# A change to a kernel

A Trainium2 kernel in raw Bass. Each change is traced through the code before it is run; then its result is given, and at the end why.

## The inputs

From the reference program:

~~~python
D_MODEL = 1024
BATCH = 1
SEQ = 256
DEPTH = 1
POOL_WINDOWS = (2, 4, 8, 16)
N_POOL_GROUPS = len(POOL_WINDOWS)
POOL_GROUP_DIM = D_MODEL // 8
POOL_WIDTH = N_POOL_GROUPS * POOL_GROUP_DIM
SSD_WIDTH = D_MODEL
SSD_HEAD_DIM = 64
SSD_HEADS = SSD_WIDTH // SSD_HEAD_DIM
SSD_GROUPS = 2
HEADS_PER_GROUP = SSD_HEADS // SSD_GROUPS
SSD_STATE = 128
SSD_CONV = 4
SSD_CHUNK = 128
CONV_DIM = SSD_WIDTH + 2 * SSD_GROUPS * SSD_STATE
MIX_WIDTH = POOL_WIDTH + SSD_WIDTH
IN_PROJ_DIM = POOL_WIDTH + SSD_WIDTH + CONV_DIM + SSD_HEADS
PEER_HEADS = 8
PEER_TOPK = 16
N_KEYS = 128
N_EXPERTS = N_KEYS * N_KEYS
D_KEY = 256
PEER_BLOCK = 128
N_MOD = 6
EPS = 1e-6
CHUNK = 64
LRU_WIDTH = D_MODEL
LRU_HEADS = 8
LRU_HEAD_DIM = LRU_WIDTH // LRU_HEADS
LRU_CONV = 4
LRU_C = 8.0
CONV_WIDTH = D_MODEL
CONV_GROUPS = 8
CONV_K = 3
N_BRANCHES = 2
IN_COLS = 2 * LRU_WIDTH + 3 * CONV_WIDTH + N_BRANCHES * D_MODEL
PEER_NKEYS = 128
PEER_N = PEER_NKEYS * PEER_NKEYS
PEER_DKEY = 256
def setup_inputs(seed=0):
    out = dict(first_inputs(seed))
    for name, value in second_inputs(seed + 1).items():
        if name != "x":
            out[name + "_2"] = value
    return out
def setup_inputs(seed=0):
    import zlib
    import numpy as np
    out = dict(_drawn_inputs(seed))
    spreads = {}
    factors = {'norm_mix': 2.856,
     'norm_ffn': 3.074,
     'pool_b': 3.633,
     'conv_b': 3.037,
     'ssd_norm': 3.465,
     'conv_a_b_2': 2.71,
     'b_a_2': 41.267,
     'b_x_2': 28.609,
     'final_g_2': 23.828,
     'd_skip': 19.202}
    for name, (base, spread) in spreads.items():
        noise = np.random.default_rng([zlib.crc32(name.encode()), seed]).standard_normal(out[name].shape)
        drawn = base * np.exp(spread * noise) if base else spread * noise
        out[name] = __import__('jax').numpy.asarray(drawn.astype(out[name].dtype))
    for name, factor in factors.items():
        out[name] = (out[name] * factor).astype(out[name].dtype)
    return out
~~~

## The kernel

This version passes the check below. Parts that the changes do not touch are left out, as marked.

~~~python
import numpy as np
import concourse.bass as bass
from concourse import mybir
from contextlib import ExitStack
P = 128
D = 1024
KC = D // P
T = 256
# ... lines 9 to 15 stand in the diff
HPG = 8
# ... lines 17 to 20 left out
TAPS_B = 3
PH = 8
LISTS = 2 * PH
# ... lines 24 to 28 left out
RING = 3
BLK = KC * P
LOWEST = -3.0e38
GATE_SCALE = 4096.0
# ... lines 33 to 36 left out
COL = {}
# ... lines 38 to 42 left out
CIDENT, CONES, CMASK, CIOTA = 0, P, 2 * P, 3 * P
NCONST = 4 * P
def decoder_kernel(nc, A, out):
# ... lines 46 to 55 left out
    with ctx:
        def sb(name, shape, dt=fp32):
            return ctx.enter_context(nc.sbuf_tensor(name, shape, dt))
        sems = {}
        def S(name):
            if name not in sems:
# ... lines 62 to 69 stand in the diff
            eng.wait_ge(S("norm_done"), 2 * NORMED.index(tag) + halves)
        def split_ready(eng, tag, halves=2):
            eng.wait_ge(S("h_split"), 2 * SPLITS.index(tag) + halves)
        xT = sb("xT", [P, KC, T])
        h_hi = sb("h_hi", [P, KC, T], fp32r)
        h_lo = sb("h_lo", [P, KC, T], fp32r)
        prm = sb("prm", [P, NCOL])
        cst = sb("cst", [P, NCONST])
        ring = sb("ring", [P, RING, BLK])
# ... lines 79 to 88 left out
        mod = sb("mod", [P, 48])
        cact = sb("cact", [P, 8])
        epsc = sb("epsc", [P, 1])
# ... lines 92 to 97 left out
        ps_all = ctx.enter_context(nc.psum_tensor("ps", [P, 8, 512], fp32))
        PS = [ps_all[:, i, :] for i in range(8)]
# ... lines 100 to 102 left out
        ones = cst[:, CONES:CONES + P]
        mask = cst[:, CMASK:CMASK + P]
        iota = cst[:, CIOTA:CIOTA + P]
        def col(name, i, n=1):
            a = COL[name][0] + i
            return prm[:, a:a + n]
        def region(at, *shape):
            n = int(np.prod(shape))
            v = arena[:, at:at + n]
            if len(shape) == 2:
                return v.rearrange("p (a b) -> p a b", b=shape[1])
            if len(shape) == 3:
                return v.rearrange("p (a b c) -> p a b c", b=shape[1], c=shape[2])
# ... lines 116 to 132 stand in the diff
        xdte = region(2048, D)
# ... lines 134 to 136 left out
        mixT = region(4864, NPOOL + SSD_TILES, T)
        tok = region(12144, 5, HEADS)
        dec = region(8016, 2, T)
# ... lines 140 to 147 stand in the diff
        cand = region(12288, TT, PH, NCAND)
# ... lines 149 to 162 left out
        G = arena[:, :].rearrange("p (i t) -> p i t", t=T)
# ... lines 164 to 187 left out
        ROW_BANKS = (0, 1, 6, 7)
        blocks = []
        def add(label, src, width=BLK, split=None):
            blocks.append((label, src, width, split))
        first = {}
        def mark(label):
            first[label] = len(blocks)
# ... lines 195 to 200 left out
        for j in [*range(12, 24), *range(0, 12)]:
            if j == 0:
                mark("w_dt")
                add("w_in", A["w_dt"], KC * HEADS)
# ... lines 205 to 216 stand in the diff
            return first["w_out"] + W_OUT.index((kind, i))
# ... lines 218 to 256 left out
        for _, _, _, who in blocks:
            split_no.append(n_split)
            n_split += 1 if who else 0
        def slot(n):
            return n % RING
# ... lines 262 to 266 left out
        def wait_parts(eng, n, at=None):
            eng.wait_ge(S(f"low{part_slot(n)}"), more_low(at) + (split_no[n] // RING + 1))
# ... lines 269 to 275 left out
        def make_high(act, m, at=None):
            act.wait_ge(S(f"block_in{slot(m)}"), more_in(at) + 16 * (m // RING + 1))
            if at:
                act.wait_ge(S("block_used"), more(at) + (m - RING + 1))
            elif last_split(m) is not None:
                act.wait_ge(S("block_used"), last_split(m) + 1)
            nc.scalar.activation(ring_hi[:, part_slot(m), :], ring[:, slot(m), :],
                                 ACT.Copy).then_inc(S("high"), 1)
        def make_low(eng, ns, n, at=None):
            eng.wait_ge(S("high"), more(at) + (split_no[n] + 1))
            ns.tensor_tensor(ring_lo[:, part_slot(n), :], ring[:, slot(n), :],
                             ring_hi[:, part_slot(n), :].bitcast(fp32), ALU.subtract)\
                .then_inc(S(f"low{part_slot(n)}"), 1)
        def full(eng, n):
            eng.wait_ge(S(f"block_in{slot(n)}"), 16 * (n // RING + 1))
        block = ctx.enter_context(nc.Block())
        @block.sync
        def _(sp):
            def ada_load(s, k):
                i = ADA_DVE.index(s)
                sp.dma_start(ada_chunks(s, 2 * k, 2), A["w_ada"][s][:, 2 * k * D:2 * (k + 1) * D])\
# ... lines 297 to 303 stand in the diff
            def experts(l):
                def table_load(name, i2, m, at=None):
                    if at:
                        wait_parts(sp, m - RING, at)
# ... lines 308 to 349 left out
                sp.wait_ge(S(f"wf_ready{l}"), PAIRS)
                sp.dma_start(xT[:, :, :], A["x_spill"]).then_inc(S(f"x_back{l}"), 16)
            sp.dma_start(prm[:, :], A["prm"]).then_inc(S("prm_in"), 16)
# ... lines 353 to 365 stand in the diff
                if label == "exp":
# ... lines 367 to 369 left out
                else:
                    load(n, src, width)
                    i = n - first["w_in"] - RING
# ... lines 373 to 379 stand in the diff
                    if n == first["wq0"] + 6 or n == first["wq1"] + 6:
                        l = 0 if n == first["wq0"] + 6 else 1
                        if l == 0:
                            sp.wait_ge(S("w_out_evac"), KC)
# ... lines 384 to 411 stand in the diff
            sp.wait_ge(S("out_done"), 16)
        @block.tensor
        def _(pe):
            mm = nc.tensor.matmul
            def norm_sum(tag, bank=4):
                for c in range(KC):
                    if c % HC == 0:
                        pe.wait_ge(S("sq_ready"), 2 * HALVED.index(tag) + c // HC + 1)
                    last = mm(PS[bank][:, 0:T], ones, sq[:, c, :], start=(c == 0), stop=(c == KC - 1))
                last.then_inc(S("sumsq"), 1)
# ... lines 422 to 430 stand in the diff
                mm(psum, s_lo, m_hi, start=start, stop=False)
                mm(psum, s_hi, m_lo, start=False, stop=False)
                return mm(psum, s_hi, m_hi, start=False, stop=stop)
            def parts(n, a, b):
                return ring_hi[:, part_slot(n), a:b], ring_lo[:, part_slot(n), a:b]
            def split_linear(n, psum, at=None, tag=None, scaled=False, chunk_sem=None, chunk_base=0, half_done=None):
                wait_parts(pe, n, at)
                for c in range(KC):
                    if tag and c % HC == 0:
                        split_ready(pe, tag, c // HC + 1)
                    if chunk_sem:
                        pe.wait_ge(S(chunk_sem), chunk_base + c + 1)
                    move = (xs_hi(c), xs_lo[:, c, :]) if scaled else (h_hi[:, c, :], h_lo[:, c, :])
                    last = product(psum, parts(n, c * P, (c + 1) * P), move, c == 0, c == KC - 1)
# ... lines 445 to 450 stand in the diff
                    last = mm(psum, ring[:, slot(n), c * width:(c + 1) * width], src[:, c, :],
                              start=(c == 0), stop=(c == chunks - 1))
                last.then_inc(S("block_used"), 1)
            pe.wait_ge(S("cst_in"), 16)
            norm_sum("mix")
# ... lines 456 to 462 stand in the diff
            last.then_inc(S("ada_ps"), 1)
            ada(0)
# ... lines 465 to 476 stand in the diff
            for i, (row, c) in enumerate([(2, 0), (2, 1), (4, 0), (4, 1), (5, 0)]):
# ... lines 478 to 480 left out
            pe.wait_ge(S("xbc_ready"), 1)
# ... lines 482 to 487 stand in the diff
                                               xbc[:, (b % 2) * 4 + k, (b // 2) * CH:(b // 2 + 1) * CH], ident)
# ... lines 489 to 506 left out
            def head_rows(h):
                if h >= len(ROW_BANKS):
                    pe.wait_ge(S("dec_ready"), h - len(ROW_BANKS) + 1)
                bank = PS[ROW_BANKS[h % 4]]
# ... lines 511 to 514 left out
                mm(bank[:, T:T + CH], pick_head, dts[:, 4, CH:], start=True, stop=True).then_inc(S("rows_ps"), 1)
            pe.wait_ge(S("xdt_ready"), 4)
            pe.wait_ge(S("w_in_evac"), 25)
# ... lines 518 to 523 stand in the diff
                pe.wait_ge(S("mdec_ready"), h + 1)
                pe.wait_ge(S("cexp_ready"), h + 1)
                if j >= 2 and h % 2 == 0:
                    pe.wait_ge(S("y_evac"), j - 1)
                pair = slice(j * P, (j + 1) * P)
                dst = PS[2 + j % 2][:, (h % 2) * T:(h % 2 + 1) * T]
                mm(dst[:, 0:CH], xdt[:, 0, pair], mdec[:, h % 2, 0:CH], start=True, stop=True)
                mm(dst[:, CH:2 * CH], xdt[:, 1, pair], mdec[:, h % 2, CH:2 * CH], start=True, stop=False)
                mm(dst[:, CH:2 * CH], stT[:, pair], cexp[:, h % 2, :],
# ... lines 533 to 574 stand in the diff
            def square_sum(c, tt, rhs, bank):
                return mm(PS[bank][:, 0:rhs.shape[-1]], sq2[:, c, tt * P:(tt + 1) * P], rhs,
# ... lines 577 to 592 stand in the diff
                    if l == 1 and j == 0:
# ... lines 594 to 739 left out
        def _(act):
            A_ = nc.scalar.activation
            def norm_act(tag, src, sem, vals, bank=4, first_blocks=None):
                for f in range(2):
                    act.wait_ge(S(sem), vals[f])
                    A_(sq[:, f * HC:(f + 1) * HC, :], src[:, f * HC:(f + 1) * HC, :], ACT.Square)\
                        .then_inc(S("sq_ready"), 1)
                if first_blocks is not None:
                    for k in range(RING):
                        make_high(act, first_blocks + k)
                act.wait_ge(S("sumsq"), NORMS.index(tag) + 1)
                A_(rstd, PS[bank][:, 0:T], ACT.Sqrt, bias=epsc[:, 0:1], scale=1.0 / D).then_inc(S("rms"), 1)
# ... lines 752 to 773 left out
            def evac_in(i):
                act.wait_ge(S("block_used"), w_in_block(i) + 1)
                src = PS[i % 3][:, 0:T]
                if i < 12:
                    A_(xbc[:, i, :], src, ACT.Identity, bias=col("conv_b", i),
# ... lines 779 to 785 stand in the diff
                    act.wait_ge(S("block_used"), first["w_dt"] + 1)
                    A_(dts[0:HEADS, 0, :], PS[5][0:HEADS, 0:T], ACT.Identity,
                       bias=prm[0:HEADS, COL["dt_bias"][0]:COL["dt_bias"][0] + 1]).then_inc(S("w_in_evac"), 1)
                    act.wait_ge(S("w_in_evac"), 13)
                    A_(dts[0:HEADS, 1, :], dts[0:HEADS, 0, :], ACT.Abs).then_inc(S("dt_abs"), 1)
# ... lines 791 to 802 left out
                if i == 16:
                    act.wait_ge(S("conv_ready"), 1)
                    A_(xbc[:, :, :], xbc[:, :, :], ACT.Silu).then_inc(S("xbc_ready"), 1)
                if i == 17:
# ... lines 807 to 812 stand in the diff
                    A_(btok[:, :, :], PS[7][:, 2 * P:4 * P].rearrange("p (g n) -> p g n", g=2), ACT.Copy)\
# ... lines 814 to 822 left out
            act.wait_ge(S("st_ps"), 1)
# ... lines 824 to 829 stand in the diff
                    act.wait_ge(S("cexp_ready"), h - 1)
                    act.wait_ge(S("mdec_ready"), h - 1)
                rows = PS[ROW_BANKS[h % 4]]
                A_(ecs[:, h % 2, :], rows[:, T:T + CH], ACT.Exp).then_inc(S("ecs_ready"), 1)
                for c in range(NCH):
# ... lines 835 to 857 stand in the diff
                        A_(qT[:, j, :], PS[j % 4][:, 0:T], ACT.Copy).then_inc(S("q_evac0"), 1)
                    elif j == 1:
                        act.wait_ge(S("root_ms"), 2)
                        A_(roots[:, :, 0:1], roots[:, :, 0:1], ACT.Sqrt).then_inc(S("root_ready"), 1)
# ... lines 862 to 1017 left out
        def _(dve):
            v = nc.vector
            counts = {}
            def link(ins, signal="dve_chain", by=1):
                counts[signal] = counts.get(signal, 0) + by
                ins.then_inc(S(signal), by)
                dve.wait_ge(S(signal), counts[signal])
            TTn, TS, STT = v.tensor_tensor, v.tensor_scalar, v.scalar_tensor_tensor
            def norm_dve(tag, src, dst, scale, shift=None):
                dve.wait_ge(S("rms"), NORMS.index(tag) + 1)
                link(v.reciprocal(rstd, rstd))
                for f in range(2):
                    half = range(f * HC, (f + 1) * HC)
                    for c in half:
                        last = STT(dst[:, c, :], src[:, c, :], scale(c), rstd, ALU.mult, ALU.mult)
                    if shift is not None:
                        link(last)
                        for c in half:
                            last = TS(dst[:, c, :], dst[:, c, :], shift(c), None, ALU.add)
                    link(last, "norm_done")
# ... lines 1038 to 1043 left out
            def ada_chunk(s, c):
                i = ADA_DVE.index(s)
# ... lines 1046 to 1052 stand in the diff
                else:
# ... lines 1054 to 1073 stand in the diff
            TTn(gain[:, :], final_gain, col("norm1", 0, KC), ALU.mult)
# ... lines 1075 to 1087 left out
            for c in range(4, KC):
                ada_chunk(0, c)
# ... lines 1090 to 1102 stand in the diff
                for k in range(TAPS - 1):
# ... lines 1104 to 1132 left out
                                            dts[H16, 3, c * CH:(c + 1) * CH], 0.0, ALU.mult, ALU.add)
# ... lines 1134 to 1139 stand in the diff
            v.tensor_copy(tok[:, 0:2, :], tok_ps[:, 0:2 * HEADS].rearrange("p (a h) -> p a h", a=2))
            TS(tok[:, 2:4, :], tok_ps[:, 2 * HEADS:4 * HEADS].rearrange("p (a h) -> p a h", a=2), -1.0, None, ALU.mult)
            link(v.tensor_copy(tok[:, 4, :], tok_ps[:, 4 * HEADS:5 * HEADS]), "tok_ready")
            for b in range(4):
# ... lines 1144 to 1147 left out
                           tok[:, c, hf * HPG:(hf + 1) * HPG][:, :, None].to_broadcast([P, HPG, HD]), ALU.mult)
# ... lines 1149 to 1154 stand in the diff
                dve.wait_ge(S("y_ps"), 2 * j + 2)
# ... lines 1156 to 1163 left out
            for h in range(HEADS):
# ... lines 1165 to 1170 left out
                dve.wait_ge(S("dec_ready"), h + 1)
# ... lines 1172 to 1198 stand in the diff
            def top16(src, src2, vals, idx, rows, each, pace):
# ... lines 1200 to 1218 left out
            def ffn0_low(c):
                dve.wait_ge(S("part_high"), KC + c + 1)
                STT(h_lo[:, c, :], hT[:, c, :], mod[:, 3 * KC + c:3 * KC + c + 1], h_hi[:, c, :].bitcast(fp32),
                    ALU.add, ALU.subtract).then_inc(S("part_split"), 1)
# ... lines 1223 to 1236 stand in the diff
                    for j in range(RING, LISTS):
# ... lines 1238 to 1560 left out
                    .then_inc(S("xs_split"), 1)
# ... lines 1562 to 1589 stand in the diff
def _columns(v):
    return np.ascontiguousarray(v.reshape(-1, P).T)
def kernel(**inputs):
    import concourse.bacc as bacc
    from concourse.bass_utils import run_bass_kernel_spmd
    I = {k: np.asarray(v) for k, v in inputs.items()}
# ... lines 1596 to 1609 left out
    cst = np.zeros((P, NCONST), f)
    cst[:, CIDENT:CIDENT + P] = np.eye(P)
# ... lines 1612 to 1620 stand in the diff
    keys1 = I["peer_subkeys_2"][0]
# ... lines 1622 to 1627 left out
    def heads(a, x):
        w = np.stack([a, x], axis=1).reshape(2, 4, 2, P, P)
# ... lines 1630 to 1636 stand in the diff
        "w_in": _chunks(w_in[:, :24 * P], P), "w_dt": _chunks(w_in[:, 24 * P:], HEADS)[0],
# ... lines 1638 to 1650 left out
    feed, A = {}, {}
    for name, a in arrays.items():
        a = np.ascontiguousarray(a)
        feed[f"in_{name}"] = a
        A[name] = nc.dram_tensor(f"in_{name}", a.shape, mybir.dt.from_np(a.dtype), kind="ExternalInput").ap()
    out = nc.dram_tensor("out", (P, KC, T), mybir.dt.float32, kind="ExternalOutput").ap()
    for name, shape in (("z0", (NKEYS // 2, P, 512)), ("z1", (NKEYS // 2, P, 512)), ("x_spill", (P, KC, T))):
        A[name] = nc.dram_tensor(f"kept_{name}", shape, mybir.dt.float32, kind="Internal").ap()
# ... lines 1659 to 1662 left out
~~~

## The check

Each version is built for the chip and then run in the instruction-level simulator with its race detector on. The run must end, and the outputs must be finite and agree with the reference within bounds. A version can fail by a data race, a semaphore race, a deadlock, NaN or inf, wrong values, a read of memory that it has not written, or a refusal by the build. The simulator fills memory that was never written with NaN and refuses most reads of bytes that still belong to an earlier tile.

## Change 1, to the kernel above

~~~diff
--- before.py
+++ after.py
@@ -9,7 +9,6 @@
 TT = T // P
 POOL_W = (2, 4, 8, 16)
 NPOOL = len(POOL_W)
-UPAD = max(POOL_W)
 SSD_TILES = 8
 XBC_TILES = 12
 HEADS = 16
@@ -62,8 +61,8 @@
                 sems[name] = ctx.enter_context(nc.semaphore(name))
             return sems[name]
         NORMS = ["mix", "ssd", "ffn0", "fin"]
-        HALVED = ["mix", "ssd", "fin"]
-        NORMED = ["ssd", "mix2", "ffn1", "fin"]
+        HALVED = ["mix", "fin"]
+        NORMED = ["mix2", "ffn1", "fin"]
         SPLITS = ["mix2", "ffn1"]
         HC = KC // 2
         def normed(eng, tag, halves=2):
@@ -116,17 +115,18 @@
             return v
         ADA_DVE = (0, 2, 3, 4, 5)
         ada_direct = region(8192, KC, D)
-        ADA_AT = {0: (0, 4096), 2: (24640, 12288), 3: (0, 8192), 4: (20544, 24640), 5: (8192, 12288)}
+        ADA_AT = {0: (0, 4096), 2: (12288, 24640), 3: (12288, 24640), 4: (0, 8192), 5: (20544, 12288)}
+        ADA_BANK = {0: 7, 2: 5, 3: 7, 4: 7, 5: 7}
+        ADA_COLS = 64
         def ada_chunks(s, c, n=1):
             return region(ADA_AT[s][c // 4] + c % 4 * D, n * D)
         ada_acc = region(16384, 2, D)
         sq = region(18432, KC, T)
         xbc = region(18432, XBC_TILES, T)
-        u_pad = region(21504, NPOOL, UPAD + T)
+        u = region(21504, NPOOL, T)
         zs = region(22592, KC, T)
         xbc_in = region(24640, XBC_TILES, TAPS - 1 + T)
         hT = region(27748, KC, T)
-        inv = region(29796, NPOOL, T)
         dts = region(30820, 6, T)
         rstd = region(32356, T)
         xdt = region(0, NCH, D)
@@ -140,8 +140,10 @@
         mdec = region(8528, 2, T)
         ecs = region(9040, 2, P)
         cexp = region(9296, 2, P)
-        p_sum = (region(10576, NPOOL, UPAD + T), region(6656, NPOOL, UPAD + T))
-        p_mix = region(9552, NPOOL, T)
+        pool_w = region(6656, NPOOL * P)
+        pooled = region(9552, TT, NPOOL * P)
+        band_a = region(10576, NPOOL, T)
+        band_b = region(11600, NPOOL, P)
         qT = region(0, LISTS, T)
         sc = region(4096, TT, LISTS, NKEYS)
         sc2 = region(8192, TT, LISTS, NKEYS)
@@ -205,12 +207,10 @@
             add("w_in", A["w_in"][j], split="dve")
         def w_in_block(i):
             return first["w_in"] + i + (i >= XBC_TILES)
-        mark("pool_w")
-        add("pool_w", A["pool_w"], NPOOL * P)
         mark("w_out")
-        W_OUT = [("pool", 0), ("pool", 1), ("pool", 2), *[("ssd", m) for m in range(6)], ("pool", 3),
-                 ("ssd", 6), ("ssd", 7)]
-        W_OUT_BANK = (0, 1, 2, 3, 4, 5, 0, 1)
+        W_OUT = [*[("pool", i) for i in range(KC // 2)], *[("ssd", m) for m in range(KC)]]
+        POOL_BANK = (4, 5, 0, 1)
+        SSD_BANK = (2, 3, 4, 5, 0, 1, 2, 3)
         for kind, i in W_OUT:
             add("w_out", A[f"w_out_{kind}"][i])
         def w_out_block(kind, i):
@@ -297,7 +297,7 @@
                     .then_inc(S(f"ada_in{i % 2}_{k}"), 16)
             def ada_direct_load(k):
                 sp.dma_start(ada_direct[:, 2 * k:2 * k + 2, :].rearrange("p c n -> p (c n)"),
-                             A["w_ada1"][:, 2 * k * D:2 * (k + 1) * D]).then_inc(S(f"ada1_in{k}"), 16)
+                             A["w_ada1"][:, 2 * k * D:2 * (k + 1) * D]).then_inc(S(f"ada_in1_{k}"), 16)
             def load(n, src, width):
                 wait_slot(sp, n)
                 sp.dma_start(ring[:, slot(n), 0:width], src).then_inc(S(f"block_in{slot(n)}"), 16)
@@ -353,13 +353,12 @@
             sp.dma_start(cst[:, :], A["cst"]).then_inc(S("cst_in"), 16)
             sp.dma_start(xT[:, :, :], A["xT"]).then_inc(S("x_in"), 16)
             for k in range(4):
-                ada_load(0, k)
+                ada_direct_load(k)
                 if k == 3:
                     load(0, *blocks[0][1:3])
-                ada_direct_load(k)
+                ada_load(0, k)
             load(1, *blocks[1][1:3])
             load(2, *blocks[2][1:3])
-            sp.dma_start(inv[:, :, :], A["inv"]).then_inc(S("inv_in"), 16)
             n = RING
             while n < len(blocks):
                 label, src, width, _ = blocks[n]
@@ -373,7 +372,15 @@
                     if i in (9, 11):
                         sp.wait_ge(S("ada_ps"), 1)
                         sp.wait_ge(S("ada_acc"), 1)
-                        ada_load(2, 2 + (i - 9) // 2)
+                        ada_load(2, (i - 9) // 2)
+                    if i == 13:
+                        sp.dma_start(pool_w, A["pool_w"]).then_inc(S("pool_in"), 16)
+                        sp.dma_start(region(10576, NPOOL * (T + P)), A["band"]).then_inc(S("pool_in"), 16)
+                    if i in (15, 17):
+                        if i == 15:
+                            sp.wait_ge(S("conv_ready"), 1)
+                            sp.wait_ge(S("block_used"), first["w_dt"] + 1)
+                        ada_load(2, 2 + (i - 15) // 2)
                     if n == first["w_in2"] + 6:
                         sp.wait_ge(S("ms_ps"), 1)
                         sp.dma_start(wg2, A["w_gates2"].rearrange("a p n -> p a n")).then_inc(S("wg2_in"), 16)
@@ -384,28 +391,22 @@
                         else:
                             sp.wait_ge(S("w_out2_evac"), KC)
                         sp.dma_start(A["x_spill"], xT[:, :, :]).then_inc(S(f"x_out{l}"), 16)
-                    if label == "pool_w":
-                        sp.wait_ge(S("conv_ready"), 1)
-                        sp.wait_ge(S("block_used"), first["w_dt"] + 1)
-                        ada_load(2, 0)
-                        ada_load(2, 1)
                     b = n - first["w_out"]
-                    if label == "w_out" and 3 <= b < 5:
-                        if b == 3:
+                    if label == "w_out" and b == 2:
+                        sp.wait_ge(S("ada_acc"), 2)
+                        for k in range(4):
+                            ada_load(3, k)
+                    if label == "w_out" and b in (6, 7):
+                        if b == 6:
                             sp.wait_ge(S("y_gated"), KC)
                             sp.wait_ge(S("pool_out"), 1)
-                        ada_load(3, 2 * b - 6)
-                        ada_load(3, 2 * b - 5)
-                    if label == "w_out" and 5 <= b < 9:
-                        if b == 5:
-                            sp.wait_ge(S("ada_acc"), 2)
-                        ada_load(4, b - 5)
-                    if label == "w_out" and b in (10, 11):
-                        if b == 10:
+                        ada_load(4, 2 * b - 12)
+                        ada_load(4, 2 * b - 11)
+                    if first["wq0"] < n <= first["wq0"] + 4:
+                        if n == first["wq0"] + 1:
+                            sp.wait_ge(S("w_out_evac"), KC)
                             sp.wait_ge(S("ada_acc"), 3)
-                        ada_load(5, b - 8)
-                    if n in (first["wq0"] + 1, first["wq0"] + 3):
-                        ada_load(5, (n - first["wq0"]) // 2)
+                        ada_load(5, n - first["wq0"] - 1)
                     n += 1
             normed(sp, "fin")
             sp.dma_start(out, hT[:, :, :]).then_inc(S("out_done"), 16)
@@ -422,9 +423,11 @@
             def ada(s):
                 i = ADA_DVE.index(s)
                 pe.wait_ge(S("ada_acc"), i + 1)
+                if i >= 2:
+                    pe.wait_ge(S("mod_ready"), i + 1)
                 for j in range(KC):
-                    last = mm(PS[7][:, s * KC + j:s * KC + j + 1], ada_acc[:, i % 2, j * P:(j + 1) * P],
-                              ones[:, 0:1], start=True, stop=True)
+                    last = mm(PS[ADA_BANK[s]][:, j * ADA_COLS:(j + 1) * ADA_COLS],
+                              ada_acc[:, i % 2, j * P:(j + 1) * P], ones[:, 0:ADA_COLS], start=True, stop=True)
                 last.then_inc(S("ada_ps"), 1)
             def product(psum, stat, move, start, stop):
                 (s_hi, s_lo), (m_hi, m_lo) = stat, move
@@ -445,6 +448,16 @@
                     if half_done and c == HC - 1:
                         last.then_inc(S(half_done), 1)
                 last.then_inc(S("block_used"), 1)
+            def split_pair(n, banks, chunk_sem, chunk_base=0):
+                for k in range(2):
+                    wait_parts(pe, n + k)
+                for c in range(KC):
+                    pe.wait_ge(S(chunk_sem), chunk_base + c + 1)
+                    for k in range(2):
+                        last = product(PS[banks[k]][:, 0:T], parts(n + k, c * P, (c + 1) * P),
+                                       (h_hi[:, c, :], h_lo[:, c, :]), c == 0, c == KC - 1)
+                        if c == KC - 1:
+                            last.then_inc(S("block_used"), 1)
             def linear(n, psum, src, width=P, chunks=KC):
                 full(pe, n)
                 for c in range(chunks):
@@ -456,7 +469,7 @@
             pe.wait_ge(S("cact_ready"), 1)
             for j in range(KC):
                 if j % 2 == 0:
-                    pe.wait_ge(S(f"ada1_in{j // 2}"), 16)
+                    pe.wait_ge(S(f"ada_in1_{j // 2}"), 16)
                 for c in range(KC):
                     last = mm(PS[5 + j // 4][:, j % 4 * P:(j % 4 + 1) * P], ada_direct[:, j, c * P:(c + 1) * P],
                               cact[:, c:c + 1].to_broadcast([P, P]), start=(c == 0), stop=(c == KC - 1))
@@ -465,12 +478,20 @@
             def in_product(i):
                 if i >= 3:
                     pe.wait_ge(S("w_in_evac"), i - 2 + (i - 3 >= XBC_TILES))
-                split_linear(w_in_block(i), PS[i % 3][:, 0:T], chunk_sem="part_split" if i == 0 else None)
-            for i in range(XBC_TILES):
+                split_linear(w_in_block(i), PS[i % 3][:, 0:T])
+            split_pair(w_in_block(0), (0, 1), "part_split")
+            for i in range(2, XBC_TILES):
                 in_product(i)
             linear(first["w_dt"], PS[5][0:HEADS, 0:T], hT, width=HEADS)
-            for i in range(XBC_TILES, XBC_TILES + 8):
+            for i in range(XBC_TILES, XBC_TILES + 7):
                 in_product(i)
+            pe.wait_ge(S("pool_in"), 32)
+            for tt in range(TT):
+                for g in range(NPOOL):
+                    last = mm(PS[3 + tt][:, g * P:(g + 1) * P], u[:, g, tt * P:(tt + 1) * P],
+                              pool_w[:, g * P:(g + 1) * P], start=True, stop=True)
+            last.then_inc(S("pooled_ps"), 1)
+            in_product(XBC_TILES + 7)
             pe.wait_ge(S("acs_ready"), 1)
             pe.wait_ge(S("dte_ready"), 1)
             pe.wait_ge(S("mod_ready"), 2)
@@ -482,6 +503,7 @@
             for g in range(2):
                 last = nc.tensor.transpose(PS[7][:, (2 + g) * P:(3 + g) * P], xbc[:, 8 + g, 0:CH], ident)
             last.then_inc(S("btok_ps"), 1)
+            pe.wait_ge(S("pooled_ready"), 1)
             for b in range(4):
                 for k in range(4):
                     last = nc.tensor.transpose(PS[3 + b][:, k * P:(k + 1) * P],
@@ -518,6 +540,21 @@
             pe.wait_ge(S("cb_ready"), 1)
             for h in range(4):
                 head_rows(h)
+            def pool_rows(m):
+                i = m // 2
+                n = w_out_block("pool", i)
+                if m % 2 == 0:
+                    full(pe, n)
+                if m == 0:
+                    pe.wait_ge(S("pool_out"), 1)
+                elif m in (4, 6):
+                    pe.wait_ge(S("dec_ready"), m // 2 + 11)
+                for c in range(NPOOL):
+                    last = mm(PS[POOL_BANK[i]][:, m % 2 * T:(m % 2 + 1) * T],
+                              ring[:, slot(n), (m % 2 * NPOOL + c) * P:][:, 0:P], mixT[:, c, :],
+                              start=(c == 0), stop=(c == NPOOL - 1))
+                if m % 2 == 1:
+                    last.then_inc(S("block_used"), 1)
             pe.wait_ge(S("st_ready"), 1)
             for h in range(HEADS):
                 g, j = h // HPG, h // 2
@@ -533,42 +570,54 @@
                    start=False, stop=True).then_inc(S("y_ps"), 1)
                 if h + 4 < HEADS:
                     head_rows(h + 4)
+                if h == 1:
+                    ada(2)
                 if h == 3:
-                    n = first["pool_w"]
-                    full(pe, n)
-                    pe.wait_ge(S("pmix_ready"), 1)
+                    pe.wait_ge(S("mod_ready"), 3)
                     for g in range(NPOOL):
-                        last = mm(PS[4 + g // 2][:, (g % 2) * T:(g % 2 + 1) * T],
-                                  ring[:, slot(n), g * P:(g + 1) * P], p_mix[:, g, :], start=True, stop=True)
-                    last.then_inc(S("block_used"), 1)
-            pe.wait_ge(S("pool_out"), 1)
-            for b, (kind, i) in enumerate(W_OUT):
-                n = first["w_out"] + b
-                full(pe, n)
-                if kind == "pool":
-                    for m in (2 * i, 2 * i + 1):
-                        if m >= 6:
-                            pe.wait_ge(S("w_out_evac"), m - 5)
-                        elif m < 2:
-                            pe.wait_ge(S("mdec_ready"), HEADS)
-                        elif m < 4:
-                            pe.wait_ge(S("y_evac"), HEADS // 2)
-                        for c in range(NPOOL):
-                            last = mm(PS[W_OUT_BANK[m]][:, 0:T], ring[:, slot(n), (m % 2 * NPOOL + c) * P:][:, 0:P],
-                                      mixT[:, c, :], start=(c == 0), stop=False)
+                        dst = PS[4 + g // 2][:, (g % 2) * T:(g % 2 + 1) * T]
+                        mm(dst, pooled[:, 0, g * P:(g + 1) * P], band_a[:, g, :], start=True, stop=False)
+                        last = mm(dst[:, P:], pooled[:, 1, g * P:(g + 1) * P], band_b[:, g, :], start=False, stop=True)
+                    last.then_inc(S("band_ps"), 1)
+                if h >= 9:
+                    pool_rows(h - 9)
+                if h == HEADS - 2:
+                    pool_rows(6)
+            pool_rows(7)
+            for c in range(KC):
+                pe.wait_ge(S("chunk_sq"), c + 1)
+                last = mm(PS[6][:, 0:T], ones, sq[:, c, :], start=(c == 0), stop=(c == KC - 1))
+                if c == KC - 1:
+                    last.then_inc(S("sumsq"), 1)
+                pe.wait_ge(S("y_scaled"), c + 1)
+                if c == 0:
+                    pe.wait_ge(S("y_evac"), HEADS // 2 - 1)
+                    full(pe, w_out_block("ssd", 0))
+                last = mm(PS[SSD_BANK[0]][:, 0:T], ring[:, slot(w_out_block("ssd", 0)), c * P:(c + 1) * P], zs[:, c, :],
+                          start=(c == 0), stop=(c == KC - 1))
+            last.then_inc(S("block_used"), 1)
+            def x_square_sum(c):
+                pe.wait_ge(S("chunk_sq"), KC + c + 1)
+                if c == 0:
+                    pe.wait_ge(S("rms"), NORMS.index("ssd") + 1)
+                last = mm(PS[6][:, 0:T], ones, sq[:, c, :], start=(c == 0), stop=(c == KC - 1))
+                if c == KC - 1:
+                    last.then_inc(S("sumsq"), 1)
+            for m in range(1, KC):
+                if m == 1:
+                    pe.wait_ge(S("y_evac"), HEADS // 2)
+                elif m < 6:
+                    pe.wait_ge(S("pool_evac"), 2 * m - 2)
                 else:
-                    for c in range(KC):
-                        if i == 0 and c % HC == 0:
-                            normed(pe, "ssd", c // HC + 1)
-                        last = mm(PS[W_OUT_BANK[i]][:, 0:T], ring[:, slot(n), c * P:(c + 1) * P], mixT[:, NPOOL + c, :],
-                                  start=False, stop=(c == KC - 1))
-                last.then_inc(S("block_used"), 1)
-                if b == 1:
-                    norm_sum("ssd", bank=6)
-                if (kind, i) == ("ssd", 0):
-                    ada(2)
-            ada(3)
+                    pe.wait_ge(S("w_out_evac"), m - 5)
+                linear(w_out_block("ssd", m), PS[SSD_BANK[m]][:, 0:T], zs)
+                if m >= 2:
+                    x_square_sum(m - 2)
+                if m == 4:
+                    ada(3)
+            x_square_sum(KC - 2)
             ada(4)
+            x_square_sum(KC - 1)
             def row_of(bank, col, tt, q):
                 return mm(PS[bank][:, col:col + P], roots[:, tt, q:q + 1].to_broadcast([P, P]), ident,
                           start=True, stop=True)
@@ -577,16 +626,12 @@
                           start=(c == 0), stop=(c == KC - 1))
             def peer(l):
                 if l == 0:
-                    for c in range(KC):
-                        pe.wait_ge(S("ffn0_sq"), c + 1)
-                        last = mm(PS[6][:, 0:T], ones, sq[:, c, :], start=(c == 0), stop=(c == KC - 1))
-                    last.then_inc(S("sumsq"), 1)
-                for j in range(LISTS):
+                    split_pair(first["wq0"], (0, 1), "part_split", KC)
+                for j in range(2 - 2 * l, LISTS):
                     if j >= 4:
                         pe.wait_ge(S(f"q_evac{l}"), j - 3)
                     if l == 0:
-                        split_linear(first["wq0"] + j, PS[j % 4][:, 0:T], chunk_sem="part_split" if j == 0 else None,
-                                     chunk_base=KC)
+                        split_linear(first["wq0"] + j, PS[j % 4][:, 0:T])
                     else:
                         split_linear(first["wq1"] + j, PS[j % 4][:, 0:T], scaled=True,
                                      chunk_sem="xs_split" if j == 0 else None, chunk_base=KC)
@@ -779,7 +824,7 @@
                        scale=col("conv_w", (TAPS - 1) * XBC_TILES + i))
                     A_(xbc_in[:, i, TAPS - 1:], src, ACT.Copy).then_inc(S("w_in_evac"), 1)
                 elif i < 16:
-                    A_(u_pad[:, i - 12, UPAD:], src, ACT.Copy).then_inc(S("w_in_evac"), 1)
+                    A_(u[:, i - 12, :], src, ACT.Copy).then_inc(S("w_in_evac"), 1)
                 else:
                     A_(zs[:, i - 16, :], src, ACT.Silu).then_inc(S("w_in_evac"), 1)
                 if i == 11:
@@ -807,6 +852,10 @@
                     act.wait_ge(S("acs_ready"), 1)
                     A_(dts[0:HEADS, 5, 0:CH], dts[0:HEADS, 4, 0:CH], ACT.Exp, scale=-1.0,
                        bias=dts[0:HEADS, 4, CH - 1:CH]).then_inc(S("dte_ready"), 1)
+                if i == 18:
+                    act.wait_ge(S("pooled_ps"), 1)
+                    A_(pooled[:, 0, :], PS[3][:, :], ACT.Copy)
+                    A_(pooled[:, 1, :], PS[4][:, :], ACT.Copy).then_inc(S("pooled_ready"), 1)
                 if i == 20:
                     act.wait_ge(S("btok_ps"), 1)
                     act.wait_ge(S("tok_ready"), 1)
@@ -824,6 +873,10 @@
             A_(stT[:, 0:512], PS[4][:, :], ACT.Copy)
             A_(stT[:, 512:1024], PS[5][:, :], ACT.Copy).then_inc(S("st_ready"), 1)
             act.wait_ge(S("tok_ready"), 1)
+            def gated(j):
+                act.wait_ge(S("y_gated"), j + 1)
+                A_(sq[:, j, :], mixT[:, NPOOL + j, :], ACT.Square).then_inc(S("chunk_sq"), 1)
+                A_(zs[:, j, :], mixT[:, NPOOL + j, :], ACT.Copy, scale=col("ssd_norm", j)).then_inc(S("y_scaled"), 1)
             for h in range(HEADS):
                 act.wait_ge(S("rows_ps"), h + 1)
                 if h >= 2:
@@ -835,23 +888,30 @@
                     last = A_(dec[:, h % 2, c * CH:(c + 1) * CH], rows[:, c * CH:(c + 1) * CH], ACT.Exp,
                               bias=tok[:, 2 + c, h:h + 1])
                 last.then_inc(S("dec_ready"), 1)
-            norm_act("ssd", mixT[:, NPOOL:, :], "y_gated", (HC, KC), bank=6)
+                if h >= 5 and h % 2 == 1:
+                    gated((h - 5) // 2)
+            gated(KC - 2)
+            gated(KC - 1)
+            act.wait_ge(S("sumsq"), NORMS.index("ssd") + 1)
+            A_(rstd, PS[6][:, 0:T], ACT.Sqrt, bias=epsc[:, 0:1], scale=1.0 / D).then_inc(S("rms"), 1)
             def peer(l, x_sem):
                 gelu = ACT.Gelu if l == 0 else ACT.Gelu_apprx_tanh
                 if l == 0:
-                    for a, b in ((0, 4), (4, 6), (6, 7), (7, 8)):
-                        act.wait_ge(S(x_sem), b)
-                        A_(sq[:, a:b, :], xT[:, a:b, :], ACT.Square).then_inc(S("ffn0_sq"), b - a)
-                    make_high(act, first["wq0"])
-                    make_high(act, first["wq0"] + 1)
+                    for m in range(KC):
+                        if m == KC - 1:
+                            make_high(act, first["wq0"])
+                        act.wait_ge(S("w_out_evac"), m + 1)
+                        A_(sq[:, m, :], xT[:, m, :], ACT.Square).then_inc(S("chunk_sq"), 1)
                     act.wait_ge(S("sumsq"), NORMS.index("ffn0") + 1)
                     A_(rstd, PS[6][:, 0:T], ACT.Sqrt, bias=epsc[:, 0:1], scale=1.0 / D).then_inc(S("rms"), 1)
-                    make_high(act, first["wq0"] + 2)
+                    make_high(act, first["wq0"] + 1)
                     act.wait_ge(S("mod_ready"), 5)
                     for c in range(KC):
-                        act.wait_ge(S("ffn0_made"), c + 1)
+                        act.wait_ge(S("part_made"), KC + c + 1)
                         A_(h_hi[:, c, :], hT[:, c, :], ACT.Identity, bias=mod[:, 3 * KC + c:3 * KC + c + 1])\
                             .then_inc(S("part_high"), 1)
+                        if c == 4:
+                            make_high(act, first["wq0"] + 2)
                 def evac_q(j):
                     if l == 0:
                         act.wait_ge(S("block_used"), first["wq0"] + j + 1)
@@ -1046,7 +1106,7 @@
                 if c == 0 and i >= 2:
                     dve.wait_ge(S("ada_ps"), i)
                 if c % 2 == 0:
-                    dve.wait_ge(S(f"ada_in{i % 2}_{c // 2}"), 16 * (i // 2 + 1))
+                    dve.wait_ge(S(f"ada_in{i % 2}_{c // 2}"), 16 * (i // 2 + 1 + i % 2))
                 acc = ada_acc[:, i % 2, :]
                 if c == 0:
                     link(TS(acc, ada_chunks(s, c), cact[:, c:c + 1], None, ALU.mult))
@@ -1054,20 +1114,19 @@
                     link(STT(acc, ada_chunks(s, c), cact[:, c:c + 1], acc, ALU.mult, ALU.add),
                          "ada_acc" if c == KC - 1 else "dve_chain")
             def ada_out(s):
-                dve.wait_ge(S("ada_ps"), {0: 2, 1: 1, 2: 3, 3: 5, 4: 5, 5: 6}[s])
+                dve.wait_ge(S("ada_ps"), {0: 2, 1: 1, 2: 3, 3: 4, 4: 5, 5: 6}[s])
                 m = mod[:, s * KC:(s + 1) * KC]
                 if s == 1:
                     link(TTn(m.rearrange("p (a b) -> p a b", b=4), ps_all[:, 5:7, ::P],
                              col("b_ada", KC, KC).rearrange("p (a b) -> p a b", b=4), ALU.add), "mod_ready")
                 else:
-                    link(TTn(m, PS[7][:, s * KC:(s + 1) * KC], col("b_ada", s * KC, KC), ALU.add), "mod_ready")
+                    link(TTn(m, PS[ADA_BANK[s]][:, ::ADA_COLS], col("b_ada", s * KC, KC), ALU.add), "mod_ready")
                 if s in (1, 4):
                     link(STT(m, m, 1.0, col("norm_mix" if s == 1 else "norm_ffn", 0, KC), ALU.add, ALU.mult))
             link(v.memset(epsc[:, :], EPS), "eps_ready")
             v.memset(eps2[:, 0:1], EPS)
             v.memset(eps2[:, 1:2], EPS * EPS)
             v.memset(sums_of[:, :, 0:1], 1.0)
-            v.memset(u_pad[:, :, 0:UPAD], 0.0)
             link(v.memset(xbc_in[:, :, 0:TAPS - 1], 0.0), "pads_ready")
             dve.wait_ge(S("prm_in"), 16)
             final_gain = col("norm_final", 0, KC)
@@ -1090,13 +1149,18 @@
             def low_in(i):
                 make_low(dve, v, w_in_block(i))
             low_in(0)
+            low_in(1)
             ada_out(1)
             ada_out(0)
-            for c in range(KC):
-                link(TS(hT[:, c, :], sq[:, c, :], mod[:, KC + c:KC + c + 1], mod[:, c:c + 1], ALU.mult, ALU.add))
-                dve.wait_ge(S("part_high"), c + 1)
-                TTn(h_lo[:, c, :], hT[:, c, :], h_hi[:, c, :].bitcast(fp32), ALU.subtract).then_inc(S("part_split"), 1)
-            low_in(1)
+            for c in range(KC + 1):
+                if c < KC:
+                    TS(hT[:, c, :], sq[:, c, :], mod[:, KC + c:KC + c + 1], mod[:, c:c + 1], ALU.mult, ALU.add)\
+                        .then_inc(S("part_made"), 1)
+                if c > 0:
+                    dve.wait_ge(S("part_high"), c)
+                    dve.wait_ge(S("part_made"), c)
+                    TTn(h_lo[:, c - 1, :], hT[:, c - 1, :], h_hi[:, c - 1, :].bitcast(fp32), ALU.subtract)\
+                        .then_inc(S("part_split"), 1)
             low_in(2)
             def conv_tile(j):
                 dve.wait_ge(S("w_in_evac"), j + 1)
@@ -1134,6 +1198,7 @@
             link(last, "acs_ready")
             for i in range(18, 24):
                 low_in(i)
+                ada_chunk(2, i - 18)
             dve.wait_ge(S("tok_ps"), 1)
             dve.wait_ge(S("btok_ps"), 1)
             tok_ps = PS[7][:, P:P + 5 * HEADS]
@@ -1149,6 +1214,8 @@
                 link(last, "xdt_ready")
             link(TTn(xdte.rearrange("p (h d) -> p h d", d=HD), xdt[:, 0, :].rearrange("p (h d) -> p h d", d=HD),
                      tok[:, 4, :][:, :, None].to_broadcast([P, HEADS, HD]), ALU.mult), "xdte_ready")
+            for c in range(6, KC):
+                ada_chunk(2, c)
             dve.wait_ge(S("btok_ready"), 1)
             dve.wait_ge(S("cb_ready"), 1)
             def y_pair(j):
@@ -1172,27 +1239,36 @@
                 TTn(mdec[:, h % 2, :], dec[:, h % 2, :], cbt[:, g, :], ALU.mult).then_inc(S("mdec_ready"), 1)
                 if h % 2 == 1 and h >= 3:
                     y_pair(h // 2 - 1)
+                if h == 2:
+                    ada_out(2)
                 if h == 8:
-                    dve.wait_ge(S("block_used"), first["pool_w"] + 1)
+                    dve.wait_ge(S("band_ps"), 1)
                     for p in range(NPOOL):
                         last = TS(mixT[:, p, :], PS[4 + p // 2][:, (p % 2) * T:(p % 2 + 1) * T], col("pool_b", p),
                                   col("pool_scale", p), ALU.add, ALU.mult)
                     last.then_inc(S("pool_out"), 1)
             y_pair(HEADS // 2 - 1)
             dve.wait_ge(S("y_gated"), KC)
-            for c in range(HC):
-                ada_chunk(2, c)
-            norm_dve("ssd", mixT[:, NPOOL:, :], mixT[:, NPOOL:, :], lambda c: col("ssd_norm", c))
-            for c in range(HC, KC):
-                ada_chunk(2, c)
-            ada_out(2)
             for m in range(KC):
-                for c in (2 * m % KC, 2 * m % KC + 1):
-                    ada_chunk(3 + m // 4, c)
+                dve.wait_ge(S("block_used"), w_out_block("pool", m // 2) + 1)
+                STT(xT[:, m, :], PS[POOL_BANK[m // 2]][:, m % 2 * T:(m % 2 + 1) * T],
+                    mod[:, 2 * KC + m:2 * KC + m + 1], xT[:, m, :], ALU.mult, ALU.add).then_inc(S("pool_evac"), 1)
+            ada_chunk(3, 0)
+            ada_chunk(3, 1)
+            dve.wait_ge(S("rms"), NORMS.index("ssd") + 1)
+            link(v.reciprocal(rstd, rstd))
+            dve.wait_ge(S("pool_evac"), KC)
+            for m in range(KC):
+                if m == KC - 1:
+                    ada_out(3)
+                    make_low(dve, v, first["wq0"])
                 dve.wait_ge(S("block_used"), w_out_block("ssd", m) + 1)
-                STT(xT[:, m, :], PS[W_OUT_BANK[m]][:, 0:T], mod[:, 2 * KC + m:2 * KC + m + 1], xT[:, m, :],
-                    ALU.mult, ALU.add).then_inc(S("w_out_evac"), 1)
-            ada_out(3)
+                part = hT[:, 6 + m % 2, :]
+                link(STT(part, PS[SSD_BANK[m]][:, 0:T], mod[:, 2 * KC + m:2 * KC + m + 1], rstd, ALU.mult, ALU.mult))
+                TTn(xT[:, m, :], part, xT[:, m, :], ALU.add).then_inc(S("w_out_evac"), 1)
+                for c in (2 * m + 2, 2 * m + 3):
+                    if c < 2 * KC:
+                        ada_chunk(3 + c // KC, c % KC)
             ada_out(4)
             dve.wait_ge(S("w_out_evac"), KC)
             LOW_EVERY = 1.45
@@ -1223,14 +1299,14 @@
             def peer(l, scale, shift):
                 wq = first[f"wq{l}"]
                 if l == 0:
-                    make_low(dve, v, wq)
                     dve.wait_ge(S("rms"), NORMS.index("ffn0") + 1)
                     link(v.reciprocal(rstd, rstd))
                     for c in range(KC):
-                        STT(hT[:, c, :], xT[:, c, :], scale(c), rstd, ALU.mult, ALU.mult).then_inc(S("ffn0_made"), 1)
+                        STT(hT[:, c, :], xT[:, c, :], scale(c), rstd, ALU.mult, ALU.mult).then_inc(S("part_made"), 1)
                         if c >= 2:
                             ffn0_low(c - 2)
-                    make_low(dve, v, wq + 1)
+                        if c == 2:
+                            make_low(dve, v, wq + 1)
                     ffn0_low(KC - 2)
                     ffn0_low(KC - 1)
                     make_low(dve, v, wq + 2)
@@ -1562,28 +1638,6 @@
             dve.wait_ge(S("w_out2_evac"), KC)
             peer(1, lambda c: col("norm2", c), None)
             norm_dve("fin", xT[:, :, :], hT[:, :, :], lambda c: col("final", c))
-        @block.gpsimd
-        def _(pool):
-            pool.wait_ge(S("w_in_evac"), 17)
-            pool.wait_ge(S("ada_ps"), 1)
-            pool.wait_ge(S("inv_in"), 16)
-            g_ = nc.gpsimd
-            n = 0
-            def link(ins):
-                nonlocal n
-                n += 1
-                ins.then_inc(S("pool_chain"), 1)
-                pool.wait_ge(S("pool_chain"), n)
-            for dst in p_sum:
-                last = g_.memset(dst[:, :, 0:UPAD], 0.0)
-            link(last)
-            for k in range(NPOOL):
-                src, dst = u_pad if k == 0 else p_sum[1 - k % 2], p_sum[k % 2]
-                link(g_.tensor_tensor(dst[:, k:, UPAD:], src[:, k:, UPAD:],
-                                      src[:, k:, UPAD - 2 ** k:UPAD - 2 ** k + T], ALU.add))
-                link(g_.tensor_tensor(p_mix[:, k, :], dst[:, k, UPAD:], inv[:, k, :], ALU.mult))
-            g_.tensor_tensor(p_mix[:, :, :], p_mix[:, :, :], u_pad[:, :, UPAD:], ALU.subtract)\
-                .then_inc(S("pmix_ready"), 1)
 def _chunks(w, n):
     k, m = w.shape
     return np.ascontiguousarray(w.reshape(k // P, P, m // n, n).transpose(2, 1, 0, 3)).reshape(m // n, P, -1)
@@ -1612,9 +1666,11 @@
     cst[:, CONES:CONES + P] = 1.0
     cst[:, CMASK:CMASK + P] = np.where(np.arange(P)[:, None] <= np.arange(P)[None, :], 0.0, -1e38)
     cst[:, CIOTA:CIOTA + P] = np.arange(P)
-    inv = np.zeros((P, NPOOL, T), f)
+    band = np.zeros((T, NPOOL, T), f)
+    at, now = np.arange(T)[:, None], np.arange(T)[None, :]
     for g, w in enumerate(POOL_W):
-        inv[:, g] = 1.0 / np.minimum(np.arange(T) + 1, w)
+        band[:, g] = np.where((at <= now) & (at > now - w), 1.0 / np.minimum(now + 1, w), 0.0) - (at == now)
+    band = np.concatenate([band[:P].reshape(P, NPOOL * T), band[P:, :, P:].reshape(P, NPOOL * P)], axis=1)
     w_in = I["w_in"][0]
     w_in2 = I["w_in_2"][0].reshape(D, 7, D)[:, [0, 2, 4, 5, 6, 3, 1]].reshape(D, 7 * D)
     keys0 = np.stack([I["sub_keys1"][0], I["sub_keys2"][0]], axis=1)
@@ -1630,7 +1686,7 @@
         return np.ascontiguousarray(w.transpose(0, 3, 1, 2, 4)).reshape(2, P, BLK)
     arrays = {
         "prm": np.concatenate([prm[n] for n, _ in _COLS], axis=1),
-        "cst": cst, "inv": inv,
+        "cst": cst, "band": band,
         "xT": I["x"][0].T.reshape(KC, P, T).transpose(1, 0, 2),
         "w_ada": I["w_ada"][0].reshape(KC, P, 6, D).transpose(2, 1, 0, 3).reshape(6, P, KC * D),
         "w_ada1": I["w_ada"][0].reshape(KC, P, 6, KC, P)[:, :, 1].transpose(1, 2, 0, 3).reshape(P, KC * D),
~~~

### Trace

**1. Hunks in order.**
- `UPAD`, the tags "ssd" in `HALVED` and `NORMED`: indices of "fin", "mix2" and "ffn1" fall by one.
- Regions: new `ADA_AT`, `ADA_BANK`, `ADA_COLS=64`, `u`, `pool_w`, `pooled`, `band_a`, `band_b`; `inv`, `p_sum`, `p_mix` and `u_pad` go.
- Blocks: `pool_w` leaves the ring; `W_OUT` becomes 4 pool then 8 ssd; `POOL_BANK`, `SSD_BANK`.
- SP: `ada_in1_k` now also counts the direct load; loads of s=2,3,4,5 move; `pool_in` is new.
- PE: `ada` writes 512 columns, `split_pair`, pooled and band products, `pool_rows`, chunked sums in PS[6], ssd products on `zs`.
- ACT: `pooled` evacuation, `gated`, `chunk_sq`, `y_scaled`, `part_made`, moved `make_high`.
- DVE: `ada_chunk` and `ada_out` moved, `pool_evac`, two-step ssd evacuation through `hT[:, 6 + m % 2]`.
- GpSimd block removed. Host: `band` replaces `inv`.

**2. Does `ada_in1_k` mix increments?** The direct load gives 16, s=2 (i=1) gives 32, s=4 (i=3) gives 48. DVE waits `16 * (i // 2 + 1 + i % 2)`: i=0:16, 1:32, 2:32, 3:48, 4:48. PE waits 16 before the direct products. The s=2 load follows SP's `wait_ge(S("ada_ps"), 1)`, s=3 follows `ada_acc` 2, s=4 follows `y_gated` KC, and s=5 follows `ada_acc` 3. Each full count is consumed before the next increment starts.

**3. Bytes under the ada loads (words).** s=2: 12288..16384 lies in `ada_direct`, released by `ada_ps`. Its second half, 24640..28736, lies on `xbc_in` (to 27748) and `hT` chunks 0..3. At i=15 SP waits for `conv_ready` and the w_dt block. s=3 reuses both halves after `ada_acc` 2. s=4: 0..4096 and 8192..12288 hold `xdt`, `xdte`, `dec`, `mdec`, `cexp`, `pooled`, band and `tok` (12144..12224). `y_gated` KC follows every y product and exponent, and `pool_out` follows `band_ps`. s=5: 20544..24640 holds the tail of `xbc`, `u` and `zs`, and `w_out_evac` KC closes that. `sq` ends at 20480. Regions of the later phase are left out, so a clash of s=5 there cannot be tested.

**4. Pool loads.** `pool_w` 6656..7168 lies in the s=0 area (SP already waited `ada_acc` 1) and under `mixT` ssd tiles 3 and 4, written only after the pooled products. Band is 1536 words, 10576..12112, below `tok`. `pooled` 9552..10576 starts where `cexp` ends. Both DMAs add 16 and PE waits 32, the full sum.

**5. Is `u` complete before the pooled product?** `in_product(18)` waits 18-2+1 = 17 evacuations: 12 + dt + four u tiles. Yes. Banks 3 and 4 are read by ACT at i=18. That wait needs only work before `in_product(19)`, which needs 18 evacuations (tile 16), so no cycle. The transposes into PS[3..6] follow `pooled_ready`.

**6. Values.** `u` chunk as stationary gives tokens × outputs. Then band_a covers source tokens 0..127 for 256 targets, and band_b covers 128..255 for targets 128..255. The window count equals `min(now + 1, w)` and the subtraction of u is on the diagonal, so W after averaging equals averaging after W. The second product has `start=False` directly after its own start in that bank, so bits are set and it adds. The next g clears bits only after the previous group is complete. Columns 0:P get no `stop`; the Trainium skill says `last_mm` has no effect on hardware.

**7. Bank 5: stT, ada(2), band, pool.** `st_ready` precedes h=0. `ada(2)` at h=1 writes eight 64-column pieces. DVE at h=2 reads `PS[5][:, ::64]`, eight values, and raises `mod_ready` to 3. PE at h=3 waits 3. DVE at h=8 waits `band_ps`; `pool_rows(0)` at h=9 waits `pool_out`. DVE reaches h=8 without needing PE h=9.

**8. `pool_rows` by hand.** h=9..14 give m=0..5; h=14 also gives 6; h=15 gives 6 again; then 7. Is the repeat harmful? Bank 1 columns 0:256 restart with `start=True` and the same operands, even m raises no `block_used`, and DVE waits for the block after m=7. It is redundant work only. Bank 0 at m=4 waits `dec_ready` 13 (head 12), and bank 1 at m=6 waits 14 (head 13): the last rows there.

**9. `gated` against `xbc`.** `sq[:, j]` is exactly `xbc[:, j]`, while `zs[:, j]` is overwritten. ACT waits `y_gated` j+1, after the pair's gate. ACT h=5 takes j=0, made by DVE at h=3 from PE h=1; h=15 takes j=5, made at DVE h=13 from PE h=11. Tiles 8..11 start at 20480, outside `sq`. The body of `y_pair` is partly left out.

**10. Sums in PS[6].** Head 14's rows were there; PE has waited mdec for heads 14 and 15. ssd 0 uses bank 2 after `y_evac` 7, ssd 1 bank 3 after 8. m=2..5 wait `pool_evac` 2,4,6,8 for banks 4,5,0,1; m=6,7 wait `w_out_evac` 1,2. The first x sum waits `rms` 2 before clearing the bank. ACT writes `sq[:, m]` again only after `w_out_evac`, past PE's last read.

**11. Cycle in the ssd tail?** DVE chunks: 3.0 and 3.1 first, m=0..2 finish s=3, m=3..6 finish s=4. PE at m=4 needs `ada_acc` 3, after DVE m=2. DVE m=7 needs `ada_ps` 4 and wq0's high part. ACT makes that before waiting `w_out_evac` 8, and the wq0 load needs only ssd 5 used. `ada(4)` needs `mod_ready` 4, raised by DVE before its m=7 evacuation. SP holds at wq0+1 only after that load, so `make_high(wq0 + 1)` is served. `rstd` is rewritten only after chunk_sq 16, past the last ssd read.

**12. `split_pair`.** Both low parts are made before DVE enters the first loop; for wq0, `make_low(wq + 1)` is at c=2 and ACT made its high part before the first `part_high`. `part_made` runs 1..8, then 9..16. Block 0 is released after all chunks, so xbc cannot overwrite `sq` early. l=0 continues from j=2, l=1 from j=0.

**13. Removed waits and other spots.** `pmix_ready`, `inv_in` and `ffn0_made` have no printed waiter left. "fin" becomes index 1 in `HALVED`, matching two users. DVE adds `part` after a linked write, and `xT` after `pool_evac` KC. ACT's `Copy` with a per-partition scale is a pointer operand the engine takes. `ada(5)` now fills all of PS[7] in lines left out; the printed lines do not decide that.

**14. Weighing.** No printed line yields a fault. The riskiest new access is `gated(j)` writing `sq` over live `xbc`, closed by `act.wait_ge(S("y_gated"), j + 1)`. What remains is unseen: the later users of 20544..24640 and of bank 7. The forecast is a pass.

Verdict before the run: it passes the check (chance of passing: 75 in 100).

### Result

The version passed the check. It also gave the right result on a Trainium2 chip.

## Why change 1 passed

A near version failed with a data race:

~~~text
PsumBankConflict: PSUM bank conflict (core 0): PE WRITE(ps) and the earlier DVE READ(ps) both use PSUM bank 2, partitions 0-31, and nothing orders them: the earlier instruction is DVE instruction #186 and engine PE is only synchronized with DVE instructions through #185.
[cut]
~~~

From that version to this one:

~~~diff
--- before.py
+++ after.py
@@ -592,4 +592,5 @@
                 pe.wait_ge(S("y_scaled"), c + 1)
                 if c == 0:
+                    pe.wait_ge(S("y_evac"), HEADS // 2 - 1)
                     full(pe, w_out_block("ssd", 0))
                 last = mm(PS[SSD_BANK[0]][:, 0:T], ring[:, slot(w_out_block("ssd", 0)), c * P:(c + 1) * P], zs[:, c, :],
~~~

The narrow place is PSUM bank 2 between the last even head pair and the first ssd product. Pair j writes `PS[2 + j % 2]`, so pair 6 is the last in bank 2; `SSD_BANK[0]` is also 2.

DVE issues `y_pair(6)` in its h = 15 pass, after that pass's `mdec_ready` increment. So `mdec_ready` 16 does not cover pair 6's read. PE's wait for pair 7, `y_evac` at `j - 1` = 6, covers pairs 0 to 5. `chunk_sq` 1 and `y_scaled` 1 rest on `y_gated` 1, pair 0. The pool waits on `dec_ready` stop at 14.

`pe.wait_ge(S("y_evac"), HEADS // 2 - 1)`, value 7, supplies the missing order. The near version lacks only this line. Its message names a PE write and an earlier DVE read of bank 2, with PE synchronized only through DVE #185 and the read at #186. That #186 is a read of `y_pair(6)` is likely, not printed.

The deciding rule is the PSUM skill page's: two engines on one bank and quadrant must be ordered; the message applies it. The old kernel put its bank 2 and 3 pool products behind `y_evac` at `HEADS // 2`. The passing version also ran correctly on the chip; no chip run of the near version is shown.

The trace in hindsight. Step 10 decided it: it placed ssd 0 in bank 2 behind `y_evac` 7 and ssd 1 in bank 3 behind 8, though without showing that no other wait covers pair 6. Step 14 named the `sq` write in `gated(j)` as riskiest; the near version broke at bank 2 instead.

Step 8's repeated `pool_rows(6)` is real: h = 14 and h = 15 both issue it.

Steps 3, 9 and 13 rested partly on left-out lines: later users of 20544..24640, the body of `y_pair`, and `ada(5)` in bank 7. The pass settles these doubts for the simulator, and the correct chip result agrees for that run.

To carry over. When a change reassigns accumulation banks or drops a norm barrier, find for each bank's first new write the last read by another engine, and check that the count waited for includes that very read, not one pair fewer.
